# A change to a kernel

A Trainium2 kernel in Tile. Each change is traced through the code before it is run; then its result is given, and at the end why.

## The inputs

From the reference program:

~~~python
D_MODEL = 2048
BATCH = 1
SEQ = 256
DEPTH = 2
CTX_LEN = 256
GRID_W = 64
D_MIX = D_MODEL
HEAD_DIM = 128
ATTN_W = D_MIX // 2
N_HEADS = ATTN_W // HEAD_DIM
N_KV_HEADS = 2
GQA_GROUP = N_HEADS // N_KV_HEADS
KV_W = N_KV_HEADS * HEAD_DIM
POOL_W = D_MIX // 4
POOL_WINDOWS = (2, 4, 8, 16)
POOL_GROUPS = len(POOL_WINDOWS)
POOL_GC = POOL_W // POOL_GROUPS
FOURIER_W = D_MIX - ATTN_W - POOL_W
FOURIER_GROUPS = 4
FOURIER_GC = FOURIER_W // FOURIER_GROUPS
OFF_Q = 0
OFF_K = OFF_Q + ATTN_W
OFF_V = OFF_K + KV_W
OFF_POOL = OFF_V + KV_W
OFF_FOURIER = OFF_POOL + POOL_W
OFF_GATE = OFF_FOURIER + FOURIER_W
IN_W = OFF_GATE + D_MIX
Q_BLOCK = 128
ROPE_THETA = 10000.0
AXIS_ROT = HEAD_DIM // 2
EPS = 1e-6
DEPTH_2 = 1
D_MIX_2 = D_MODEL
GM_WIDTH = D_MIX_2 // 2
LRU_WIDTH = D_MIX_2 - GM_WIDTH
CHUNK = 128
GM_HEADS = 8
GM_HEAD_DIM = GM_WIDTH // GM_HEADS
LRU_HEADS = 8
LRU_BLOCK = LRU_WIDTH // LRU_HEADS
LRU_CONV = 4
LRU_C = 8.0
FFN_MULT = 3
D_FF = FFN_MULT * D_MODEL
def setup_inputs(seed=0):
    out = dict(first_inputs(seed))
    for name, value in second_inputs(seed + 1).items():
        if name != "x":
            out[name + "_2"] = value
    return out
def setup_inputs(seed=0):
    import zlib
    import numpy as np
    out = dict(_drawn_inputs(seed))
    spreads = {}
    factors = {'ctx': 3.182,
     'ada_b': 5.725,
     'norm_g': 8.0,
     'q_norm_g': 8.0,
     'k_norm_g': 8.0,
     'pool_scale': 8.0,
     'gm_v_g_2': 3.728,
     'gm_v_b_2': 21.489,
     'lru_ba_2': 24.499,
     'lru_bx_2': 8.0,
     'ffn_conv_b_2': 4.719}
    for name, (base, spread) in spreads.items():
        noise = np.random.default_rng([zlib.crc32(name.encode()), seed]).standard_normal(out[name].shape)
        drawn = base * np.exp(spread * noise) if base else spread * noise
        out[name] = __import__('jax').numpy.asarray(drawn.astype(out[name].dtype))
    for name, factor in factors.items():
        out[name] = (out[name] * factor).astype(out[name].dtype)
    return out
~~~

## The kernel

This version passes the check below. Parts that the changes do not touch are left out, as marked.

~~~python
from collections import deque
from contextlib import ExitStack, nullcontext
from functools import partial
import concourse.bass as bass
import concourse.tile as tile
from concourse import mybir
F32 = mybir.dt.float32
F32R = mybir.dt.float32r
AF = mybir.ActivationFunctionType
ALU = mybir.AluOpType
AX = mybir.AxisListType
PSUM = bass.MemoryType.PSUM
DRAM = bass.MemoryType.DRAM
P = 128
D = 2048
KT = D // P
NX = 256
NT = 512
IN_W = 4608
DFF = 6144
EPS = 1e-6
LN_EPS = 1e-5
WINDOWS = (2, 4, 8, 16)
def f(ap):
    return ap.bitcast(F32)
class Kern:
    def __init__(self, ctx, tc, a, out):
        self.tc, self.nc, self.a, self.out = tc, tc.nc, a, out
        self.pg = ctx.enter_context(tc.tile_pool(name="pg", bufs=1))
        self.ps = ctx.enter_context(tc.tile_pool(name="ps", bufs=1, space=PSUM))
        self.dr = ctx.enter_context(tc.tile_pool(name="dr", bufs=1, space=DRAM))
        self.q_slot = 0
        self.halves = {}
        self.queue, self.active = deque(), []
        self.slot, self.start_rate, self.start_acc, self.spent = 0, 0.5, 0.0, 0.0
        self.nacc = 0
        self.late = self.hot = False
    def A(self, name, dt=F32, shape=(P, 512)):
        return self.pg.tile(list(shape), dt, tag="A", bufs=48, name=name)
    def B(self, name, dt=F32, shape=(P, 512)):
        return self.pg.tile(list(shape), dt, tag="B", bufs=12, name=name)
    def C(self, name, dt=F32, shape=(P, 512)):
        return self.pg.tile(list(shape), dt, tag="C", bufs=8, name=name)
    def S(self, name, dt=F32, shape=(P, 512)):
        return self.pg.tile(list(shape), dt, tag="S", bufs=7, name=name)
    def half(self, name, i):
        if i % 2 == 0:
            self.halves[name] = self.C(name)
        return self.halves[name][:, (i % 2) * 256:(i % 2 + 1) * 256]
    def E(self, name, shape=(P, 512)):
        return self.pg.tile(list(shape), F32, tag="E", bufs=2, name=name)
    def one(self, name, shape, dt=F32, bufs=1):
        return self.pg.tile(list(shape), dt, tag=name, bufs=bufs, name=name)
    def small(self, name, shape):
        return self.pg.tile(list(shape), F32, tag="sm%d" % shape[-1], bufs=6 if shape[-1] < 64 else 2, name=name)
    BANKS = {"acc": 4, "misc": 3, "ada": 1}
    def bank(self, tag, name):
        return self.ps.tile([P, 512], F32, tag=tag, bufs=self.BANKS[tag], name=name)
    def accs(self, n, ring=None):
        if ring is None:
            ring = ["acc"] * 4 + (["ada"] if self.late else [])
        r = [self.bank(ring[(self.nacc + i) % len(ring)], "acc") for i in range(n)]
        self.nacc += n
        return r
    def misc(self, name="misc"):
        return self.bank("misc", name)
    def _issue(self, kind, src, nk, width):
        if kind == "page":
            raw = self.B("apage")
        else:
            raw = self.pg.tile([P, 1024], F32, tag="wraw", bufs=5, name="wraw")
        dst = raw[:, :width]
        if nk > 1:
            dst = dst.rearrange("p (k c) -> p k c", k=nk)
            src = src.rearrange("(k p) c -> p k c", p=P)
        self.nc.sync.dma_start(dst, src)
        return raw
    def _split(self, raw, width):
        hi = self.pg.tile([P, 1024], F32R, tag="whi", bufs=3, name="whi")
        lo = self.pg.tile([P, 1024], F32R, tag="wlo", bufs=3, name="wlo")
        with self.tc.high_priority() if self.hot else nullcontext():
            self.split(hi[:, :width], lo[:, :width], raw[:, :width])
        return hi, lo
    def execute(self, steps, ahead=3):
        plan = [r for st in steps for r in st[0]]
        ready = []
        p = nsplit = live = 0
        for reqs, fn in steps:
            n = len(reqs)
            if not n:
                fn()
                continue
            while len(ready) < min(len(plan), p + n + max(ahead, 2 * n)):
                ready.append(self._issue(*plan[len(ready)]))
            while nsplit < len(ready) and (plan[nsplit][0] != "w" or live < 3):
                if plan[nsplit][0] == "w":
                    ready[nsplit] = self._split(ready[nsplit], plan[nsplit][3])
# ... lines 98 to 104 left out
        self.flush()
    def defer(self, fn, *args):
        self.queue.append((fn, args))
    def rate(self, r):
        self.start_rate, self.start_acc = r, 0.0
    def _advance(self, item):
        try:
            item[0] = self.slot + next(item[1])
        except StopIteration:
            self.active.remove(item)
    def tick(self):
        self.slot += 1
        for item in list(self.active):
            if item[0] <= self.slot:
                self._advance(item)
        self.start_acc = min(self.start_acc + self.start_rate, 4.0)
        while self.start_acc >= 1.0 and self.queue and len(self.active) < 4:
            self.start_acc -= 1.0
            fn, args = self.queue.popleft()
            g = fn(*args)
            if g is not None:
# ... lines 126 to 128 left out
    def flush(self):
        self.until(lambda: not (self.queue or self.active))
    def until(self, cond):
        for _ in range(10000):
            if cond():
                return
            self.tick()
        raise RuntimeError("tasks that never end")
    def spend(self, us):
        self.spent += us
        while self.spent >= 1.25:
            self.spent -= 1.25
            self.tick()
    @staticmethod
    def mix_in(main, bg, first=0, per=1.0):
        out, bg, acc = [], list(bg), 0.0
        for i, st in enumerate(main):
            out.append(st)
            if i >= first:
                acc += per
                while acc >= 1.0 and bg:
                    out.append(bg.pop(0))
                    acc -= 1.0
        return out, bg
    def chunks(self, ncols, ks):
        kc = 1024 // ncols
        return [ks[i:i + kc] for i in range(0, len(ks), kc)]
    def req(self, w, c0, ncols, ch):
        return "w", w[ch[0] * P:(ch[-1] + 1) * P, c0:c0 + ncols], len(ch), len(ch) * ncols
    def mm3(self, out, lhi, llo, rhi, rlo, start, stop):
        mm = self.nc.tensor.matmul
        mm(out, lhi, rhi, start=start, stop=False)
        mm(out, lhi, rlo, start=False, stop=False)
        mm(out, llo, rhi, start=False, stop=stop)
    def proj_steps(self, w, c0, ncols, ks, body, merge):
        chs = self.chunks(ncols, ks)
        groups = [[ch] for ch in chs[:-merge]] + [chs[-merge:]]
        def step(i, chs, *ws):
            terms = [(k, kk * ncols, hi, lo) for ch, (hi, lo) in zip(chs, ws) for kk, k in enumerate(ch)]
            body(terms, i == 0, i == len(groups) - 1)
        return [([self.req(w, c0, ncols, ch) for ch in g], partial(step, i, g)) for i, g in enumerate(groups)]
    def proj_fm(self, w, c0, ncols, ks, hi, lo, n, evac, tags=None, merge=None):
        per = 512 // n
        nt = ncols // P
        banks = []
        def body(terms, first, last):
            if first:
                banks.extend(self.accs(nt // per, tags))
            for t in range(nt):
                b, i = divmod(t, per)
                dst = banks[b][:, i * n:(i + 1) * n]
                for x, (k, o, whi, wlo) in enumerate(terms):
                    cs = slice(o + t * P, o + (t + 1) * P)
                    self.mm3(dst, whi[:, cs], wlo[:, cs], hi(k), lo(k), first and x == 0 and i == 0,
                             last and x == len(terms) - 1 and i == per - 1)
                if last and i == per - 1:
                    evac(b, banks[b])
                self.spend(len(terms) * 3 * n / 2400.0)
        return self.proj_steps(w, c0, ncols, ks, body, merge or (2 if ncols == 1024 and tags is None else 1))
    def proj_tm(self, w, c0, ncols, ks, hi, lo, ntok, evac, tags=None, merge=None):
        nh = ncols // 512
        banks = []
        def body(terms, first, last):
            if first:
                banks.extend(self.accs(nh * ntok, tags))
            for h in range(nh):
                for t in range(ntok):
                    ps = banks[h * ntok + t]
                    for x, (k, o, whi, wlo) in enumerate(terms):
                        cs = slice(o + h * 512, o + (h + 1) * 512)
                        self.mm3(ps, hi(k)[:, t * P:(t + 1) * P], lo(k)[:, t * P:(t + 1) * P], whi[:, cs], wlo[:, cs],
                                 first and x == 0, last and x == len(terms) - 1)
                    if last:
                        evac(t, h, ps)
                    self.spend(len(terms) * 3 * 512 / 2400.0)
        return self.proj_steps(w, c0, ncols, ks, body, merge or (2 if ncols == 1024 and tags is None else 1))
    def split(self, hi, lo, src):
        self.nc.scalar.copy(hi, src)
        self.nc.vector.tensor_tensor(lo, src, f(hi), ALU.subtract)
    def ada_round(self, l, f0, n):
        w = self.a["ada_w"]
        kp = 512 // n
        kc = max(2, kp)
        st = {}
        def step(k0, *ws):
            nc = self.nc
            if k0 == 0:
                st["ps"] = self.bank("ada", "ada_ps")
            for kk in range(0, kc, 2):
                for j in range(4):
                    k = kk + j // 2
                    o = k % kp * n
                    nc.tensor.matmul(st["ps"][32 * j:32 * j + 32, :n], self.cstat[:, k0 + k, :],
                                     ws[k // kp * 2 + j % 2][:, o:o + n],
                                     start=k0 + kk == 0, stop=k0 + kk == KT - 2, tile_position=(0, 32 * j))
            if k0 + kc == KT:
                self.ada_sb = self.S("ada_sb")
                nc.scalar.copy(self.ada_sb[:, :n], st["ps"][:, :n])
        return [([("page", w[l, k * P:(k + kp) * P, c0:c0 + n], kp, 512)
                  for k in range(k0, k0 + kc, kp) for c0 in (f0, D + f0)], partial(step, k0)) for k0 in range(0, KT, kc)]
    def ada_finish(self, l, f0, n):
        nc = self.nc
        nb = n // P
        sb = self.ada_sb
        tp = self.misc("ada_t")
        for b in range(nb):
            nc.tensor.transpose(tp[:, b * P:(b + 1) * P], sb[:, b * P:(b + 1) * P], self.ident)
        tv = tp[:, :n].rearrange("p (b j m) -> p b j m", b=nb, m=32)
        ad = self.ad[l]
        t0 = f0 // P
        for i in range(2):
            s = slice(i * KT + t0, i * KT + t0 + nb)
            nc.vector.tensor_tensor(ad[:, s, :], tv[:, :, i, 0:2],
                                    self.adab[l][:, s].unsqueeze(2).to_broadcast([P, nb, 2]), ALU.add)
# ... lines 243 to 246 left out
    def ada_span(self, l, c0, nm):
        w = self.a["ada_w"]
        acc = []
        def step(k0, wt):
            nc = self.nc
            if k0 == 0:
                acc.append(self.E("acc0"))
                if nm == 2:
                    acc.append(self.bank("ada", "acc1"))
            for k in (k0, k0 + 1):
                x = wt[:, (k - k0) * 512:(k - k0 + 1) * 512]
                for m in range(nm):
                    cm = self.silu_c[:, m * 16 + k:m * 16 + k + 1]
                    if k == 0:
                        nc.vector.tensor_scalar(acc[m], x, cm, None, ALU.mult)
                    else:
                        nc.vector.scalar_tensor_tensor(acc[m], x, cm, acc[m], ALU.mult, ALU.add)
            if k0 == KT - 2:
                sums = []
                for m in range(nm):
                    sums.append(self.S("ada_acc"))
                    nc.scalar.copy(sums[m], acc[m])
                self.defer(self.ada_sum, l, c0, sums)
        return [([("raw", w[l, k * P:(k + 2) * P, c0:c0 + 512], 2, 1024)],
                 partial(step, k)) for k in range(0, KT, 2)]
    def ada_sum(self, l, c0, sums):
# ... lines 273 to 276 left out
        ps = self.misc("ada_ps")
# ... lines 278 to 288 left out
        t0 = c0 // P
        bias = self.adab[l][:, t0:t0 + 4].rearrange("p (j b) -> p b j", j=2)
        for m in range(nm):
            o = ad[:, t0:t0 + 4, m].rearrange("p (j b) -> p b j", j=2)
            nc.vector.tensor_tensor(o, tv[:, :, 2 * m:2 * m + 2, 0], bias, ALU.add)
        if 16 <= t0 < 32:
            ng = self.col("norm_g", l * 16 + t0 - 16, 4).unsqueeze(2).to_broadcast([P, 4, 2])
            nc.vector.scalar_tensor_tensor(self.gs[l][:, t0 - 16:t0 - 12, :], ad[:, t0:t0 + 4, :], 1.0, ng,
                                           ALU.add, ALU.mult)
    def col(self, name, i0=0, n=1):
        o = self.cmap[name] + i0
        return self.cols[:, o:o + n]
    def setup(self):
# ... lines 302 to 319 left out
        self.silu_c = th
        self.cstat = self.E("cstat", shape=(P, KT, 32))
        nc.vector.memset(self.cstat, 0.0)
        for m in range(2):
# ... lines 324 to 329 left out
    def columns(self, q, group):
        for _ in self.columns_later(q, group):
            pass
# ... lines 333 to 347 left out
    def dft_consts(self):
        nc, a = self.nc, self.a
        q = nc.gpsimd
        self.cn = self.C("cn", shape=(P, 2, 256))
        self.sn = self.C("sn", shape=(P, 2, 256))
        self.rcnt = self.one("rcnt", [P, 4, 16])
        self.ccsc = self.C("ccsc", shape=(P, 256))
        q.dma_start(self.ccsc, a["k_ccsc"])
        q.dma_start(self.rcnt, a["k_rcnt"].partition_broadcast(P))
        q.dma_start(self.cn, a["k_cn"].rearrange("(t p) m -> p t m", p=P))
        q.dma_start(self.sn, a["k_sn"].rearrange("(t p) m -> p t m", p=P))
    def setup_late(self):
# ... lines 360 to 370 left out
        for g in groups:
            self.defer(self.columns_later, q, g)
    def rope_consts(self, l):
        nc, a = self.nc, self.a
        q = nc.gpsimd
# ... lines 376 to 381 left out
        for n, sc in (("q", scale), ("k", 1.0)):
# ... lines 383 to 394 left out
            self.tab[n], self.gb[n] = t, g
    def mix_consts(self, l):
        nc, a = self.nc, self.a
        q = nc.gpsimd
# ... lines 399 to 415 left out
    def rstd_small(self, out, ss, n):
        nc = self.nc
        nc.vector.tensor_scalar(out, ss, 1.0 / n, EPS, ALU.mult, ALU.add)
        nc.gpsimd.tensor_tensor(out, out, self.nhalf[:, :out.shape[-1]], ALU.pow)
    def token_sums(self, sq, nt):
        s = self.misc("ssum")
        for t in range(nt):
            self.nc.tensor.matmul(s[:, t:t + 1], sq[:, t * P:(t + 1) * P], self.ones[:, 0:1], start=True, stop=True)
        return s[:, :nt]
    def rstd_col(self, sq, nt, n):
        s = self.token_sums(sq, nt)
        col = self.small("rs_col", (P, 4))[:, :nt]
        self.rstd_small(col, s, n)
        return col
    def rstd_tokens(self, sq, nt, n):
        return self.bcast_cols(self.rstd_col(sq, nt, n), nt)
    def bcast_cols(self, col, nt):
        nc = self.nc
        r = self.misc("rbc")
        for t in range(nt):
            b = self.small("bcw", (P, P))
            if t % 2:
                nc.scalar.activation(b, self.ident, AF.Copy, scale=col[:, t:t + 1])
            else:
                nc.vector.tensor_scalar(b, self.ident, col[:, t:t + 1], None, ALU.mult)
            nc.tensor.matmul(r[:, t * P:(t + 1) * P], self.ones, b, start=True, stop=True)
        return r
    def load_x(self):
        nc, a = self.nc, self.a
        xs = (a["x"][0], a["ctx"][0])
        ssp = self.one("ssp", [P, 4, 4])
        rs = self.one("rs0", [P, 4])
        xt = [[], [], [], []]
        for j in range(4):
            for t in range(4):
                x = self.A("xt")
                nc.sync.dma_start(x, xs[t // 2][(t % 2) * P:(t % 2 + 1) * P, j * 512:(j + 1) * 512])
                junk = self.S("junk")
                nc.scalar.activation(junk, x, AF.Square, accum_out=ssp[:, t, j:j + 1])
                xt[j].append(x)
        for k in range(KT):
            tp = self.misc("xT")
            for t in range(4):
                nc.tensor.transpose(tp[:, t * P:(t + 1) * P], xt[k // 4][t][:, k % 4 * P:(k % 4 + 1) * P], self.ident)
            self.xT.append(self.A("xT"))
            nc.vector.tensor_copy(self.xT[k], tp)
        ss = self.one("ss0", [P, 4])
        nc.vector.tensor_reduce(ss, ssp, axis=AX.X, op=ALU.add)
        self.rstd_small(rs, ss, D)
        rb = self.bcast_cols(rs, 4)
        self.rb0 = self.E("rb0")
        nc.scalar.copy(self.rb0, rb)
    def h_layer0(self, k):
        hi, lo = self.A("hhi", F32R), self.A("hlo", F32R)
        for m in range(2):
            s = slice(m * 256, (m + 1) * 256)
            self.modulate(0, k, m, self.rb0[:, s], hi[:, s], lo[:, s])
        self.h.append((hi, lo))
    def modulate(self, l, k, m, rb, hi, lo):
        nc = self.nc
        y = self.S("xn")
        sh = self.ad[l][:, k, m:m + 1]
        nc.vector.scalar_tensor_tensor(y[:, :256], self.xT[k][:, m * 256:(m + 1) * 256], self.gs[l][:, k, m:m + 1], rb,
                                       ALU.mult, ALU.mult)
        nc.scalar.activation(hi, y[:, :256], AF.Identity, bias=sh)
        nc.vector.scalar_tensor_tensor(lo, y[:, :256], sh, f(hi), ALU.add, ALU.subtract)
    def end_startup(self):
        self.hot = True
        self.in_order.__exit__(None, None, None)
    def spill_x(self, ks):
        if 0 in ks:
            self.xd = self.dr.tile([D, NT], F32, name="xd")
        dep = mybir.DependencyInfo(mybir.DependencyClass.Sync, mybir.DependencyReason.DATA)
        for k in ks:
            ins = self.nc.sync.dma_start(self.xd[k * P:(k + 1) * P, :], self.xT[k])
            self.tc.add_manual_dep(getattr(ins, "ins", ins), self.fin, dep, reason="after the startup's loads")
    def Q(self, name):
        return self.A(name) if self.l == 0 else self.B(name)
    def qk_post(self, n, t, y, nh):
        nc = self.nc
        w = nh * P
        z = self.S("qz")
        yv = y[:, :w].rearrange("p (h d) -> p h d", h=nh)
        zv = z[:, :w].rearrange("p (h d) -> p h d", h=nh)
        nc.scalar.activation(z[:, :w], y[:, :w], AF.Square)
        ss = self.small("qss", (P, 4))[:, :nh]
        nc.vector.tensor_reduce(ss, zv, axis=AX.X, op=ALU.add)
        rs = self.small("qrs", (P, 4))[:, :nh]
        self.rstd_small(rs, ss, P)
        nc.vector.tensor_tensor(yv, yv, rs.unsqueeze(2).to_broadcast([P, nh, P]), ALU.mult)
        if t >= 2:
            nc.gpsimd.tensor_tensor(yv, yv, self.gb[n].unsqueeze(1).to_broadcast([P, nh, P]), ALU.mult)
            return
        tab = self.tab[n]
        z5 = z[:, :w].rearrange("p (h x s i) -> p h x s i", h=nh, x=2, s=2)
        y5 = y[:, :w].rearrange("p (h x s i) -> p h x s i", h=nh, x=2, s=2)
        sv = tab[:, 1, t].rearrange("p (x s i) -> p x s i", x=2, s=2)
        for s in range(2):
            nc.vector.tensor_tensor(z5[:, :, :, s, :], y5[:, :, :, 1 - s, :],
                                    sv[:, :, s, :].unsqueeze(1).to_broadcast([P, nh, 2, 32]), ALU.mult)
        nc.vector.tensor_tensor(yv, yv, tab[:, 0, t].unsqueeze(1).to_broadcast([P, nh, P]), ALU.mult)
        nc.vector.tensor_tensor(y[:, :w], y[:, :w], z[:, :w], ALU.add)
    def evac_kv(self, t, ps):
        nc = self.nc
        y = self.Q("kq")
        nc.scalar.copy(y[:, 0:256], ps[:, 0:256])
        nc.scalar.copy(self.v[t // 2][:, t % 2, :], ps[:, 256:512])
        self.defer(self.k_tail, t, y)
    def k_tail(self, t, y):
        nc = self.nc
        self.qk_post("k", t, y, 2)
        yield 10
        tp = self.misc("kTp")
        for h in range(2):
            nc.tensor.transpose(tp[:, h * P:(h + 1) * P], y[:, h * P:(h + 1) * P], self.ident)
        for h in range(2):
            nc.scalar.copy(self.kT[h][:, t * P:(t + 1) * P], tp[:, h * P:(h + 1) * P])
        self.nk += 1
        self.q_slot = self.slot
    def evac_q(self, g, t, ps):
        y = self.Q("qq")
        self.nc.scalar.copy(y, ps)
        self.defer(self.q_tail, g, t, y)
    def q_tail(self, g, t, y):
        nc = self.nc
        self.qk_post("q", t, y, 4)
        yield 10
        tp = self.misc("qTp")
        for h in range(4):
            nc.tensor.transpose(tp[:, h * P:(h + 1) * P], y[:, h * P:(h + 1) * P], self.ident)
        qT = self.B("qT")
        nc.scalar.copy(qT, tp)
        self.qT[g, t] = qT
    def attention(self, g, t, h):
        nc = self.nc
        while (g, t) not in self.qT or self.nk < 4 or self.slot < self.q_slot + 2:
            yield 1
        k0, nk = (0, 512) if t < 2 else (256, 256)
        sc = self.misc("sc")
        nc.tensor.matmul(sc[:, :nk], self.qT[g, t][:, h * P:(h + 1) * P], self.kT[g][:, k0:k0 + nk], start=True, stop=True)
        mx = self.small("mx", (P, 1))
        nc.vector.tensor_reduce(mx, sc[:, :nk], axis=AX.X, op=ALU.max, negate=True)
# ... lines 558 to 560 left out
        rc = self.small("rc", (P, 1))
        nc.vector.reciprocal(rc, sm)
        nc.vector.tensor_scalar(p[:, :nk], p[:, :nk], rc, None, ALU.mult)
        yield 3
        tp = self.misc("pTp")
        for c in range(nk // P):
            nc.tensor.transpose(tp[:, c * P:(c + 1) * P], p[:, c * P:(c + 1) * P], self.ident)
        pT = self.S("pT")
        nc.scalar.copy(pT[:, :nk], tp[:, :nk])
        yield 2
        o = self.misc("pv")
        for c in range(nk // P):
            nc.tensor.matmul(o[:, :P], self.v[(k0 // P + c) // 2][:, c % 2, g * P:(g + 1) * P], pT[:, c * P:(c + 1) * P],
                             start=c == 0, stop=c == nk // P - 1)
        nc.vector.tensor_copy(self.mixed(g * 4 + h)[:, t * P:(t + 1) * P], o[:, :P])
    def pool_branch(self, gi, src, n):
        nc = self.nc
        us = []
        for s in range(n // 256):
            u = self.Q("pu")
            nc.gpsimd.memset(u[:, 0:8], 0.0)
            nc.gpsimd.memset(u[:, 264:272], 0.0)
            nc.scalar.copy(u[:, 8:264], src[:, s * 256:(s + 1) * 256])
            us.append(u)
        self.defer(self.pool_tail, gi, us, n)
    def pool_tail(self, gi, us, n):
        nc = self.nc
        win = WINDOWS[gi]
        res = self.S("pooled")
        for s, u in enumerate(us):
            cur, half = u, 1
            lo, hi = 0, 272
            while half < win:
                nw = self.S("pw_")
                a, b = (1, 0) if half == 1 else (half // 2, half // 2)
                lo, hi = lo + a, hi - b
                nc.gpsimd.tensor_tensor(nw[:, lo:hi], cur[:, lo - a:hi - a], cur[:, lo + b:hi + b], ALU.add)
                cur = nw
                half *= 2
            r = res[:, s * 256:(s + 1) * 256]
            nc.vector.scalar_tensor_tensor(r, cur[:, 8:264], 1.0 / win, u[:, 8:264], ALU.mult, ALU.subtract)
            for e, t in ((0, 0), (8, 248)):
                nc.vector.tensor_tensor(r[:, t:t + 8], cur[:, 8 + t:16 + t], self.rcnt[:, gi, e:e + 8], ALU.mult)
                nc.vector.tensor_tensor(r[:, t:t + 8], r[:, t:t + 8], u[:, 8 + t:16 + t], ALU.subtract)
        yield 10
        y = self.misc("poolmm")
        nc.tensor.matmul(y[:, :n], self.pw[:, gi, :], res[:, :n], start=True, stop=True)
        nc.scalar.activation(self.mixed(8 + gi)[:, :n], y[:, :n], AF.Copy, scale=self.col("pool_scale", self.l * 4 + gi))
    def fourier_branch(self, gi, src, n):
        u = self.mixed(12 + gi)
        self.nc.scalar.copy(u[:, :n], src)
        self.defer(self.fourier_tail, gi, u, n)
    def fourier_tail(self, gi, u, n):
        nc = self.nc
        yield 2
        for i in range(n // 256):
            zp = self.misc("fz")
            for t in range(2):
                nc.tensor.matmul(zp[:, t * 256:(t + 1) * 256], u[:, (i * 2 + t) * P:(i * 2 + t + 1) * P],
                                 self.ab[gi // 2][:, gi % 2, :], start=True, stop=True)
            z = self.S("fzs", shape=(P, 2, 256))
            nc.vector.tensor_copy(z.rearrange("p a b -> p (a b)"), zp)
            yield 3
            y = self.misc("fy")
            for t in range(2):
                nc.tensor.matmul(y[:, :256], z[:, t, 0:P], self.cn[:, t, :], start=t == 0, stop=False)
                nc.tensor.matmul(y[:, :256], z[:, t, P:2 * P], self.sn[:, t, :], start=False, stop=t == 1)
            nc.scalar.copy(self.mixed(12 + gi)[:, i * 256:(i + 1) * 256], y[:, :256])
    def gate(self, j, src, n):
        nc = self.nc
        t = self.S("th")
        nc.scalar.activation(t[:, :n], src, AF.Tanh, scale=0.5)
        nc.vector.scalar_tensor_tensor(t[:, :n], t[:, :n], 1.0, src, ALU.add, ALU.mult)
        m = self.mixed(j)[:, :n]
        nc.vector.scalar_tensor_tensor(m, t[:, :n], 0.5, m, ALU.mult, ALU.mult)
    def layer0(self):
        nc, a = self.nc, self.a
        w_in, w_out = a["w_in"][0], a["w_out"][0]
        self.nh = 0
        self.h, self.mix, self.qT, self.pr = [], [None] * KT, {}, {}
        def mixed(j):
            if self.mix[j] is None:
                self.mix[j] = self.A("mix")
            return self.mix[j]
        self.mixed = mixed
        hi = lambda k: self.h[k][0]
        lo = lambda k: self.h[k][1]
        ks = list(range(KT))
        fm = lambda c0, n, evac, **kw: self.proj_fm(w_in, c0, n, ks, hi, lo, NT, evac, **kw)
        pool = lambda b: (lambda t, ps: self.pool_branch(b + t, ps, NT))
        kvc, pc = self.chunks(512, ks), self.chunks(256, ks)
        kv = self.proj_tm(w_in, 1024, 512, ks, hi, lo, 4, lambda t, h, ps: self.evac_kv(t, ps))
        p01 = fm(1536, 256, pool(0), tags=["misc", "misc"])
        steps = []
        side, done = [], 0
        for size in [256] * 7 + [128] * 2:
            m, left = self.mix_in(self.ada_round(0, done * P, size), side[:-1], per=0.8)
            steps += m + left + side[-1:] + [([], partial(self.ada_finish, 0, done * P, size))]
            if done == 4:
                steps.append(([], partial(self.rope_consts, 0)))
            new = done + size // P
            steps += [([], partial(self.h_layer0, k)) for k in range(done, new)]
            side = [st for st, ch in list(zip(p01, pc)) + list(zip(kv, kvc)) if done <= ch[-1] < new]
            done = new
            if done == 12:
                steps.append(([], self.kv_alloc))
        ada = []
        for l, first, last in ((0, 4096, 6144), (1, 0, 4096)):
            for c0 in range(first, last, 512):
                ada += self.ada_span(l, c0, 2)
        for c0 in range(4096, 5120, 512):
            ada += self.ada_span(1, c0, 1)
        later = lambda fn, *args: ([], partial(self.defer, fn, *args))
        flush = [([], self.flush)]
        main = [([], partial(self.spill_x, range(16))), ([], self.end_startup), later(self.mix_consts, 0)] + side
        for g in range(2):
            main += self.proj_tm(w_in, g * 512, 512, ks, hi, lo, 4, lambda t, h, ps, g=g: self.evac_q(g, t, ps))
            main += [later(self.attention, g, t, h) for t in range(4) for h in range(4)]
        main.append(([], self.setup_late))
        main += fm(2048, 512, lambda t, ps: self.fourier_branch(t, ps, NT))
        main += fm(2048 - 256, 256, pool(2))
        order = list(range(8, 16)) + list(range(8))
        def prod(j):
            ph, pl = self.A("phi", F32R), self.A("plo", F32R)
            self.split(ph, pl, self.mix[j])
            self.pr[j] = (ph, pl)
        prods = [([], partial(prod, j)) for j in order]
        for g in (2, 3, 0, 1):
            if g == 0:
                main += flush
            gate = fm(2560 + g * 512, 512, lambda t, ps, g=g: self.gate(g * 4 + t, ps, NT))
            if g == 1:
                gate, _ = self.mix_in(gate, prods[:12], per=2.0)
            main += gate
        main += prods[12:]
        def reload(g):
            for k in range(g * 4, g * 4 + 4):
                self.xT[k] = self.A("xT")
                nc.gpsimd.dma_start(self.xT[k], self.xd[k * P:(k + 1) * P, :])
        def resid(k, ps, ms):
            xT = self.xT[k]
            for i, m in enumerate(ms):
                s = slice(m * 256, (m + 1) * 256)
                nc.vector.scalar_tensor_tensor(xT[:, s], ps[:, i * 256:(i + 1) * 256], self.ad[0][:, 32 + k, m:m + 1],
                                               xT[:, s], ALU.mult, ALU.add)
            if k == 0:
                self.sqa = self.E("sqa")
            s = slice(ms[0] * 256, (ms[-1] + 1) * 256)
            self.sum_sq(self.sqa[:, s], xT[:, s], k == 0)
        def evac(g, b, ps):
            resid(g * 4 + b, ps, (0, 1))
        def evac_half(m, b, ps):
            for j in range(2):
                resid(12 + b * 2 + j, ps[:, j * 256:(j + 1) * 256], (m,))
        for g in range(3):
            main.append(([], partial(reload, g)))
            main += self.proj_fm(w_out, g * 512, 512, order, lambda k: self.pr[k][0], lambda k: self.pr[k][1], NT,
                                 partial(evac, g))
            if g == 1:
                main += [([], partial(self.rope_consts, 1)), later(self.mix_consts, 1)]
        main.append(([], partial(reload, 3)))
        for m in (1, 0):
            s = slice(m * 256, (m + 1) * 256)
            main += self.proj_fm(w_out, 1536, 512, order, lambda k, s=s: self.pr[k][0][:, s],
                                 lambda k, s=s: self.pr[k][1][:, s], NX, partial(evac_half, m))
            main.append(later(self.h_layer1, m))
        n_proj = sum(1 for st in main if st[0]) - 12
        out, acc, done = [], 0.0, 0
        for st in main:
            out.append(st)
            if st[0]:
                acc += len(ada) / n_proj
                while done < len(ada) and done < acc:
                    out.append(ada[done])
                    done += 1
        return steps + out + ada[done:]
    def kv_alloc(self):
        self.kT = [self.B("kT") for _ in range(2)]
        self.v = [self.B("v", shape=(P, 2, 256)) for _ in range(2)]
        self.nk = 0
    def sum_sq(self, acc, x, first):
        nc = self.nc
        if first:
            nc.scalar.activation(acc, x, AF.Square)
            return
        n = x.shape[-1]
        sq = self.S("sqt")
        nc.scalar.activation(sq[:, :n], x, AF.Square)
        nc.gpsimd.tensor_tensor(acc, acc, sq[:, :n], ALU.add)
    def h_layer1(self, m):
        nc = self.nc
        s = slice(m * 256, (m + 1) * 256)
        yield 3
        col = self.rstd_col(self.sqa[:, s], 2, D)
        yield 2
        rb = self.bcast_cols(col, 2)
        for k in range(KT):
            self.modulate(1, k, m, rb[:, :256], self.pr[k][0][:, s], self.pr[k][1][:, s])
            if k % 2:
                yield 1
        self.nh += 1
    def begin_layer1(self):
        self.l = 1
        self.late = True
        self.qT = {}
        self.kv_alloc()
        self.mixed = lambda j: self.xT[j][:, 256:512]
        self.h = self.pr
    def layer1(self):
        nc, a = self.nc, self.a
        w_in, w_out = a["w_in"][1], a["w_out"][1]
        ks = list(range(KT))
        hi = lambda k: self.h[k][0][:, 0:256]
        lo = lambda k: self.h[k][1][:, 0:256]
        later = lambda fn, *args: ([], partial(self.defer, fn, *args))
        steps = [([], self.begin_layer1)]
        for m in (1, 0):
            sl = slice(m * 256, (m + 1) * 256)
            steps.append(([], lambda m=m: self.until(lambda: self.nh >= 2 - m)))
            steps += self.proj_tm(w_in, 1024, 512, ks, lambda k, s=sl: self.h[k][0][:, s], lambda k, s=sl: self.h[k][1][:, s],
                                  2, lambda t, h, ps, m=m: self.evac_kv(m * 2 + t, ps))
        main = []
        for g in range(2):
            main += self.proj_tm(w_in, g * 512, 512, ks, hi, lo, 2, lambda t, h, ps, g=g: self.evac_q(g, t, ps))
            main += [later(self.attention, g, t, h) for t in range(2) for h in range(4)]
        def evac_pf(b, ps):
            for j in range(2):
                i = b * 2 + j
                if i < 4:
                    self.pool_branch(i, ps[:, j * 256:(j + 1) * 256], NX)
                else:
                    self.fourier_branch(i - 4, ps[:, j * 256:(j + 1) * 256], NX)
        def evac_g(g, b, ps):
            for j in range(2):
                i = g * 8 + b * 2 + j
                self.gate(i, ps[:, j * 256:(j + 1) * 256], NX)
                self.split(self.h[i][0][:, 256:512], self.h[i][1][:, 256:512], self.mixed(i))
        main += self.proj_fm(w_in, 1536, 1024, ks, hi, lo, NX, evac_pf)
        for g in (1, 0):
            if g == 0:
                main.append(([], self.flush))
            main += self.proj_fm(w_in, 2560 + g * 1024, 1024, ks, hi, lo, NX, partial(evac_g, g))
        ada = []
        for c0 in range(5120, 6144, 512):
            ada += self.ada_span(1, c0, 1)
        main, ada = self.mix_in(main, ada, first=20, per=0.6)
        steps += main + ada
        order = list(range(8, 16)) + list(range(8))
        def evac(g, b, ps):
            for j in range(2):
                k = g * 8 + b * 2 + j
                x = self.xT[k][:, 0:256]
                nc.vector.scalar_tensor_tensor(x, ps[:, j * 256:(j + 1) * 256], self.ad[1][:, 32 + k, 0:1], x,
                                               ALU.mult, ALU.add)
                self.after_layer1(k)
        def begin_out():
            sq = self.E("sq1")
            self.sqx, self.sqy = sq[:, 0:256], sq[:, 256:512]
        steps += [([], begin_out), later(self.block2_consts)]
        for g in range(2):
            steps += self.proj_fm(w_out, g * 1024, 1024, order, lambda k: self.h[k][0][:, 256:512],
                                  lambda k: self.h[k][1][:, 256:512], NX, partial(evac, g))
        return steps
    def after_layer1(self, k):
        nc = self.nc
        x = self.xT[k][:, 0:256]
        fg = self.col("final_norm_g", k)
        nc.vector.tensor_scalar(self.xT[k][:, 256:512], x, fg, None, ALU.mult)
        self.sum_sq(self.sqx, x, k == 0)
        self.sum_sq(self.sqy, self.xT[k][:, 256:512], k == 0)
        h = self.S("h2")
        nc.vector.tensor_scalar(h[:, :256], self.xT[k][:, 256:512], self.col("norm1_g", k), None, ALU.mult)
        hi, lo = self.h[k]
        self.split(hi[:, 0:256], lo[:, 0:256], h[:, :256])
# ... lines 835 to 858 left out
    def block2_consts(self):
# ... lines 860 to 862 left out
        T = lambda n: self.one("spl_" + n, [P, 8])
# ... lines 864 to 912 left out
    def block2(self):
        nc, a = self.nc, self.a
        w_in, w_out = a["w_in_2"][0], a["w_out_2"][0]
        ks = list(range(KT))
        hi = lambda k: self.h[k][0][:, 0:256]
        lo = lambda k: self.h[k][1][:, 0:256]
        self.xr, self.yl, self.ym = [None] * 8, [None] * 8, [None] * 8
        self.vt, self.yh, self.h3 = {}, {}, []
        later = lambda fn, *args: ([], partial(self.defer, fn, *args))
        def begin():
            sqp = self.E("sqp")
            self.sqm, self.sql = sqp[:, 0:256], sqp[:, 256:512]
        steps = [([], self.flush), later(self.block2_rstd), later(begin), ([], partial(self.rate, 0.8))]
# ... lines 926 to 934 left out
        def begin_out():
            self.sq2 = self.E("sq2")[:, 0:256]
            self.x2d = self.dr.tile([NX, D], F32, name="x2d")
        steps.append(([], begin_out))
        def evac(g, b, ps):
            for j in range(2):
                self.resid2(g * 8 + b * 2 + j, ps[:, j * 256:(j + 1) * 256])
# ... lines 942 to 944 left out
        def end():
            yield 8
            rb = self.rstd_tokens(self.sq2, 2, D)
            self.r3b = self.E("r3b", shape=(P, 256))
            nc.vector.tensor_copy(self.r3b, rb[:, :256])
        steps.append(later(end))
        return steps
    def scaled(self, name, ps, r):
        x = self.S(name)
        self.nc.vector.tensor_tensor(x.rearrange("p (j t) -> p j t", j=2), ps.rearrange("p (j t) -> p j t", j=2),
                                     r.unsqueeze(1).to_broadcast([P, 2, 256]), ALU.mult)
        return x
    def lru_front(self, b, ps):
        x = self.scaled("xl", ps, self.r12b)
        for j in range(2):
            self.defer(self.lru_conv, b * 2 + j, x[:, j * 256:(j + 1) * 256])
    def lru_conv(self, i, x):
        nc = self.nc
        y = self.half("xr", i)
        cw = lambda w: self.col("lru_conv_w", w * 8 + i)
        nc.scalar.activation(y, x, AF.Identity, scale=cw(3), bias=self.col("lru_conv_b", i))
        for d in (1, 2, 3):
            nc.vector.scalar_tensor_tensor(y[:, d:], x[:, :256 - d], cw(3 - d), y[:, d:], ALU.mult, ALU.add)
        self.xr[i] = y
# ... lines 969 to 990 left out
    def lru_scan(self, i):
        nc = self.nc
        th, a, b = self.xT[i][:, 0:256], self.xT[8 + i][:, 0:256], self.xr[i]
        nc.scalar.activation(th, th, AF.Sqrt, scale=-1.0)
        nc.gpsimd.tensor_tensor(b, b, th, ALU.mult)
        nc.vector.tensor_tensor_scan(th, a, b, 0.0, ALU.mult, ALU.add)
    def lru_out(self, b, ps):
        g = self.scaled("gl", ps, self.r12b)
        self.nc.scalar.activation(g, g, AF.Gelu_apprx_tanh)
        for j in range(2):
            self.defer(self.lru_gate, b * 2 + j, g[:, j * 256:(j + 1) * 256])
    def lru_gate(self, i, g):
        nc = self.nc
        y = self.xT[i][:, 0:256]
        nc.vector.tensor_tensor(y, y, g, ALU.mult)
        self.yl[i] = y
        self.sum_sq(self.sql, y, i == 0)
    def evac_v(self, t, h, ps):
        nc = self.nc
        v = self.C("vt")
        nc.scalar.activation(v, ps, AF.Gelu_apprx_tanh, scale=self.r12[:, t:t + 1])
        self.vt[t, h] = v
    def layernorm_v(self, t):
        nc = self.nc
        st = self.small("bst", (P, 12))
# ... lines 1016 to 1027 left out
    def gm_out(self, b, ps):
        u = self.scaled("gu", ps, self.r12b)
        self.nc.scalar.activation(u, u, AF.Gelu_apprx_tanh)
        for j in range(2):
            self.gm_mix(b * 2 + j, u[:, j * 256:(j + 1) * 256])
# ... lines 1033 to 1068 left out
        hi, lo = t3[:, 0:256], t3[:, 256:512]
# ... lines 1070 to 1073 left out
    def spill_x2(self, j):
        nc = self.nc
        yield 3
        for t in range(2):
            tp = self.misc("x2t")
            for b in range(4):
                nc.tensor.transpose(tp[:, b * P:(b + 1) * P], self.xT[j * 4 + b][:, t * P:(t + 1) * P], self.ident)
            s = self.S("x2s")
            nc.scalar.copy(s, tp)
            nc.gpsimd.dma_start(self.x2d[t * P:(t + 1) * P, j * 512:(j + 1) * 512], s)
    def ffn_conv(self, i, ps):
        nc = self.nc
        xy = self.S("fxy")
        x, y = xy[:, 0:256], xy[:, 256:512]
        nc.vector.tensor_tensor(x, ps, self.r3b, ALU.mult)
        cw = lambda w: self.col("ffn_conv_w%d" % w, i)
        nc.scalar.activation(y, x, AF.Identity, scale=cw(2), bias=self.col("ffn_conv_b", i))
        for d in (1, 2):
            nc.vector.scalar_tensor_tensor(y[:, d:], x[:, :256 - d], cw(2 - d), y[:, d:], ALU.mult, ALU.add)
        return y
# ... lines 1094 to 1096 left out
        ks = list(range(KT))
        hi = lambda k: self.h3[k][0]
        lo = lambda k: self.h3[k][1]
# ... lines 1100 to 1102 left out
        def gate_tail(g, i, ps):
            y = self.ffn_conv(g * 8 + i, ps)
            ge[i] = self.half("ge", i)
            nc.scalar.activation(ge[i], y, AF.Gelu_apprx_tanh)
        def val_tail(g, i, ps):
            y = self.ffn_conv(48 + g * 8 + i, ps)
            nc.vector.tensor_tensor(y, y, ge[i], ALU.mult)
            t = self.A("act", F32R)
            self.split(t[:, 0:256], t[:, 256:512], y)
            act[g * 8 + i] = (t[:, 0:256], t[:, 256:512])
        def evac_gate(g, b, ps):
            for j in range(2):
                self.defer(gate_tail, g, b * 2 + j, ps[:, j * 256:(j + 1) * 256])
        def evac_val(g, b, ps):
            for j in range(2):
                self.defer(val_tail, g, b * 2 + j, ps[:, j * 256:(j + 1) * 256])
        steps = [([], partial(self.rate, 0.3))]
# ... lines 1120 to 1123 left out
        def begin_down():
            self.ssf = self.one("ssf", [P, 2, 4])
            for j in range(4):
                t = self.C("fg")
                nc.scalar.dma_start(t, a["final_g_2"][j * 512:(j + 1) * 512].partition_broadcast(P))
                fg.append(t)
            for t in range(2):
                for j in range(4):
                    r = self.B("x2r")
                    nc.gpsimd.dma_start(r, self.x2d[t * P:(t + 1) * P, j * 512:(j + 1) * 512])
                    res[t, j] = r
        steps.append(([], begin_down))
        def evac(j0, t, h, ps):
            j = j0 + h
            r = res[t, j]
            nc.vector.tensor_tensor(r, ps, r, ALU.add)
            junk = self.S("junk2")
            nc.scalar.activation(junk, r, AF.Square, accum_out=self.ssf[:, t, j:j + 1])
            (nc.vector if j == 3 else nc.gpsimd).tensor_tensor(r, r, fg[j], ALU.mult)
# ... lines 1143 to 1161 left out
    def run(self):
        self.l = 0
        self.xT = []
        E = mybir.EngineType
        self.in_order = self.tc.manual_schedule(engines={E.DVE, E.Pool})
        self.in_order.__enter__()
        self.setup()
        self.load_x()
        self.execute(self.layer0() + self.layer1() + self.block2() + self.ffn())
def build(tc, a, out):
    with ExitStack() as ctx:
        Kern(ctx, tc, a, out).run()
# ... lines 1174 to 1192 left out
        lo = np.clip(t - w // 2, 0, NX - 1)
        hi = np.clip(t + (w - w // 2) - 1, 0, NX - 1)
# ... lines 1195 to 1197 left out
_INS = ["x", "c", "ctx", "c_ctx", "ada_w", "ada_b", "norm_g", "w_in", "q_norm_g", "k_norm_g", "pool_w", "pool_scale",
# ... lines 1199 to 1202 left out
def kernel(**inputs):
# ... lines 1204 to 1210 left out
    for n, v in given.items():
        arrays[f"in_{n}_dram"] = v
        aps[n] = nc.dram_tensor(f"in_{n}_dram", v.shape, mybir.dt.from_np(v.dtype), kind="ExternalInput").ap()
    out = nc.dram_tensor("out_0_dram", (1, NX, D), F32, kind="ExternalOutput").ap()
# ... lines 1215 to 1219 left out
~~~

## The check

Each version is built for the chip and then run in the instruction-level simulator with its race detector on. The run must end, and the outputs must be finite and agree with the reference within bounds. A version can fail by a data race, a semaphore race, a deadlock, NaN or inf, wrong values, a read of memory that it has not written, or a refusal by the build. The simulator fills memory that was never written with NaN and refuses most reads of bytes that still belong to an earlier tile. Tile gives a tile its slot at its first write; tiles of one tag take their slots in the order in which the code first writes them, while other ready work may be reordered; a deadlock over slots is found when the kernel is built.

## Change 1, to the kernel above

~~~diff
--- before.py
+++ after.py
@@ -457,7 +457,7 @@
             tp = self.misc("xT")
             for t in range(4):
                 nc.tensor.transpose(tp[:, t * P:(t + 1) * P], xt[k // 4][t][:, k % 4 * P:(k % 4 + 1) * P], self.ident)
-            self.xT.append(self.A("xT"))
+            self.xT.append(self.A("xT") if k < 14 else self.C("xT"))
             nc.vector.tensor_copy(self.xT[k], tp)
         ss = self.one("ss0", [P, 4])
         nc.vector.tensor_reduce(ss, ssp, axis=AX.X, op=ALU.add)
@@ -515,6 +515,30 @@
                                     sv[:, :, s, :].unsqueeze(1).to_broadcast([P, nh, 2, 32]), ALU.mult)
         nc.vector.tensor_tensor(yv, yv, tab[:, 0, t].unsqueeze(1).to_broadcast([P, nh, P]), ALU.mult)
         nc.vector.tensor_tensor(y[:, :w], y[:, :w], z[:, :w], ALU.add)
+    def part_page(self, name, key, i, ps):
+        if i == 0:
+            self.parts[name, key] = self.mixed(12 + key) if name == "f" else self.Q(name)
+            self.nc.scalar.copy(self.parts[name, key], ps)
+        else:
+            y = self.parts[name, key]
+            self.nc.vector.tensor_tensor(y, ps, y, ALU.add)
+        return self.parts[name, key]
+    def part_kv(self, i, t, ps):
+        if i < 3:
+            self.part_page("kq", t, i, ps)
+            return
+        y = self.parts["kq", t]
+        self.nc.vector.tensor_tensor(y[:, 0:256], ps[:, 0:256], y[:, 0:256], ALU.add)
+        self.nc.vector.tensor_tensor(self.v[t // 2][:, t % 2, :], ps[:, 256:512], y[:, 256:512], ALU.add)
+        self.defer(self.k_tail, t, y)
+    def part_q(self, i, g, t, ps):
+        y = self.part_page("qq", (g, t), i, ps)
+        if i == 3:
+            self.defer(self.q_tail, g, t, y)
+    def part_fourier(self, i, gi, ps):
+        u = self.part_page("f", gi, i, ps)
+        if i == 3:
+            self.defer(self.fourier_tail, gi, u, NT)
     def evac_kv(self, t, ps):
         nc = self.nc
         y = self.Q("kq")
@@ -582,7 +606,7 @@
             nc.gpsimd.memset(u[:, 264:272], 0.0)
             nc.scalar.copy(u[:, 8:264], src[:, s * 256:(s + 1) * 256])
             us.append(u)
-        self.defer(self.pool_tail, gi, us, n)
+        self.queue.appendleft((self.pool_tail, (gi, us, n)))
     def pool_tail(self, gi, us, n):
         nc = self.nc
         win = WINDOWS[gi]
@@ -637,7 +661,7 @@
         nc, a = self.nc, self.a
         w_in, w_out = a["w_in"][0], a["w_out"][0]
         self.nh = 0
-        self.h, self.mix, self.qT, self.pr = [], [None] * KT, {}, {}
+        self.h, self.mix, self.qT, self.pr, self.parts = [], [None] * KT, {}, {}, {}
         def mixed(j):
             if self.mix[j] is None:
                 self.mix[j] = self.A("mix")
@@ -648,22 +672,29 @@
         ks = list(range(KT))
         fm = lambda c0, n, evac, **kw: self.proj_fm(w_in, c0, n, ks, hi, lo, NT, evac, **kw)
         pool = lambda b: (lambda t, ps: self.pool_branch(b + t, ps, NT))
-        kvc, pc = self.chunks(512, ks), self.chunks(256, ks)
-        kv = self.proj_tm(w_in, 1024, 512, ks, hi, lo, 4, lambda t, h, ps: self.evac_kv(t, ps))
         p01 = fm(1536, 256, pool(0), tags=["misc", "misc"])
-        steps = []
-        side, done = [], 0
-        for size in [256] * 7 + [128] * 2:
-            m, left = self.mix_in(self.ada_round(0, done * P, size), side[:-1], per=0.8)
-            steps += m + left + side[-1:] + [([], partial(self.ada_finish, 0, done * P, size))]
-            if done == 4:
-                steps.append(([], partial(self.rope_consts, 0)))
-            new = done + size // P
-            steps += [([], partial(self.h_layer0, k)) for k in range(done, new)]
-            side = [st for st, ch in list(zip(p01, pc)) + list(zip(kv, kvc)) if done <= ch[-1] < new]
-            done = new
-            if done == 12:
-                steps.append(([], self.kv_alloc))
+        def ada_chunk(f0, n, extra=()):
+            t0, nb = f0 // P, n // P
+            return (self.ada_round(0, f0, n) + [([], partial(self.ada_finish, 0, f0, n))]
+                    + [([], partial(self.h_layer0, k)) for k in range(t0, t0 + nb)] + list(extra))
+        def part(i):
+            ks = list(range(4 * i, 4 * i + 4))
+            st = self.proj_tm(w_in, 1024, 512, ks, hi, lo, 4, lambda t, h, ps: self.part_kv(i, t, ps))
+            for g in range(2):
+                st += self.proj_tm(w_in, g * 512, 512, ks, hi, lo, 4, lambda t, h, ps, g=g: self.part_q(i, g, t, ps))
+            return st + self.proj_fm(w_in, 2048, 512, ks, hi, lo, NT, partial(self.part_fourier, i)) + [p01[i]]
+        parts = [part(i) for i in range(4)]
+        steps = ada_chunk(0, 256)
+        m, left = self.mix_in(ada_chunk(256, 256), parts[0][:1], first=4, per=1.0)
+        steps += m + left + [([], partial(self.rope_consts, 0))]
+        bg = [ada_chunk(512, 256) + ada_chunk(768, 256),
+              [([], partial(self.spill_x, range(8)))] + ada_chunk(1024, 256) + ada_chunk(1280, 256),
+              [([], partial(self.spill_x, range(8, 12)))] + ada_chunk(1536, 256) + ada_chunk(1792, 128)
+              + ada_chunk(1920, 128)]
+        for i in range(3):
+            m, left = self.mix_in(parts[i][1 if i == 0 else 0:], bg[i], per=len(bg[i]) / (8.0 if i == 0 else 9.0))
+            steps += m + left
+        steps += [([], self.kv_alloc), ([], partial(self.spill_x, range(12, 16))), ([], self.end_startup)]
         ada = []
         for l, first, last in ((0, 4096, 6144), (1, 0, 4096)):
             for c0 in range(first, last, 512):
@@ -672,12 +703,9 @@
             ada += self.ada_span(1, c0, 1)
         later = lambda fn, *args: ([], partial(self.defer, fn, *args))
         flush = [([], self.flush)]
-        main = [([], partial(self.spill_x, range(16))), ([], self.end_startup), later(self.mix_consts, 0)] + side
-        for g in range(2):
-            main += self.proj_tm(w_in, g * 512, 512, ks, hi, lo, 4, lambda t, h, ps, g=g: self.evac_q(g, t, ps))
-            main += [later(self.attention, g, t, h) for t in range(4) for h in range(4)]
+        main = [later(self.mix_consts, 0)] + parts[3]
+        main += [later(self.attention, g, t, h) for g in range(2) for t in range(4) for h in range(4)]
         main.append(([], self.setup_late))
-        main += fm(2048, 512, lambda t, ps: self.fourier_branch(t, ps, NT))
         main += fm(2048 - 256, 256, pool(2))
         order = list(range(8, 16)) + list(range(8))
         def prod(j):
~~~

### Trace

1. Hunks in order.
 - `load_x`: xT 14 and 15 move from tag A (48 slots) to tag C (8 slots).
 - New `part_page`, `part_kv`, `part_q` and `part_fourier` accumulate four partial sums in SBUF pages: kq and qq through `Q` (tag A in layer 0), and fourier in `mixed(12+key)` (tag A).
 - `pool_branch`: `pool_tail` is pushed to the front of the queue.
 - `layer0`: gains the dict `self.parts`; the startup loop becomes `ada_chunk`, `part(i)` and `bg`; the spills are split into 0-7, 8-11 and 12-15; `kv_alloc` moves next to the last spill.
 - `main`: starts with `mix_consts` and `parts[3]`, then defers all 32 attentions at once; the separate q and fourier projections are gone.

2. Does `part(i)` compute the right sums? For i=0, `proj_tm` over ks [0..3] with 512 columns gives chunks [0,1] and [2,3], so two steps. A part has 2 kv + 4 q + 2 fourier + `p01[i]` = 9 steps. `body` sets start on its first group and calls evac on its last. `part_page` copies at i=0 and adds at i=1..3. `part_kv` at i=3 adds the last quarter, with v written straight from `ps[:, 256:512]` plus y. `i` and `g` are bound by the function argument and the default. The values are right.

3. Operand legality: `tensor_tensor(y, ps, y, ALU.add)` has one PSUM input, and the Trainium skill's PSUM page allows VectorE one. All pages are fp32 in SBUF. Legal.

4. Is h written before use? `parts[0][:1]` needs h0 and h1 and is inserted from bg index 4, after `ada_chunk(0, 256)`. Chunk [2,3] comes after `m + left`, where h2 and h3 are made. `parts[1]` needs h4..7, which all of `bg[0]` produced; `left` is appended in each case. Closed by `steps += m + left`.

5. PSUM: `p01` holds two misc banks from `p01[0]` to `p01[3]`, leaving one for `ada_t` and the tails. Each misc tile there is written and evacuated within one segment of code, so one bank suffices. Acc has four banks and every projection uses four.

6. Tag A. After `bg[0]`: xT 14, h 16, kq 4, qq 8, f 4 = 46. `spill_x(range(8))` leaves 38, and h8..11 bring 46. `spill_x(range(8, 12))` leaves 42; h12 and h13 bring 46, and h14 brings 48. h15 needs two more, while xT12 and xT13 are freed only by `spill_x(range(12, 16))`, later in the code. Is that a deadlock? Only DVE and Pool are held in code order. The spill is on the sync queue and depends on data already written and on `self.fin`, whose setting is left out. It writes no new tag A tile, so it can be scheduled before h15's `hi`. No cycle follows from the printed lines.

7. Tag A later: 32 h + 16 pages = 48 when `pool_branch` needs 4 pu; the 4 kq leave through `k_tail`, which takes no A slot. After the tails, 36 + mix 8, 9 + mix 0..3 + pu 4 + mix 10, 11 = 48. The front push makes the pool tails run before attention g=1 writes mix 4..7. It fits.

8. Does gate g=2 read mixed(10) after `pool_tail`? Each projection step spends 5.12 us, about 4.1 ticks. Pool(2) is queued near tick 53, starts within about 10 ticks and writes 10 ticks later; the gate evacuates near tick 83. Ordered.

9. The queue behind 32 attentions at once: what else waits in it? `ada_span` ends with `sums.append(self.S("ada_acc"))`, twice for nm=2, and `self.defer(self.ada_sum, l, c0, sums)`. Those S slots (`bufs=7`) are held until `ada_sum` runs, and `defer` appends at the back. How many spans can be pending?

10. `ada` has 12 spans of 8 steps plus 2 of 8 = 112. Main has 9 + 4 + 32 + 24 + 16 = 85 projection steps, so `n_proj` = 73 and 1.534 ada steps follow each. Spans complete after projection steps 5, 10, 15, 21 and 26. The attentions are deferred after step 9, so the sums of spans 2, 3, 4 and 5 all sit behind 32 of them.

11. When do the attentions drain? `start_rate` is 0.5 per tick and at most 4 are active. The k and q tails live 10 ticks each: 12 of them take three waves, to about tick 37; pool tails 0 and 1 and the fourier tails fill the slots to about 46. Attentions then start at about 0.5 per tick with pool tails 2 and 3 in front, so the 32nd starts at about tick 106 to 118. The flush comes at step 29, near tick 119. Span 4's sums come at step 21 (tick 86), when spans 2 and 3 are still waiting: 6 of 7 S slots are held. Span 5 at step 26 (tick 106) would make 8.

12. Was it so before? There, 16 attentions were deferred after g=0 and 16 after g=1, eight projection steps apart, with about 1.2 ada steps per projection step. The backlog stayed near what 33 ticks start, so fewer sums waited. The new grouping creates the pile-up.

13. Can the build get past one free S slot? Attention writes `pT = self.S("pT")` and holds it over `yield 2`. Its p tile is made in left-out lines, so its tag is not known. The gate needs `self.S("th")` too. With about three attentions interleaved, pT0, o0, pTp1, pT1 come in code order. If p is in S, pT0 waits for p1's slot, p1 is released by the transposes into pTp1, and pTp1 follows o0 in the misc order, which waits for pT0: a cycle. With span 5 also pending, 8 S tiles would be needed at once.

14. Can `ada_sum` jump ahead? It takes `self.misc("ada_ps")`, and misc tiles are first written in code order, behind the blocked attentions' misc tiles. Hence it cannot free the sums early.

15. Remaining places. B: kT 2, v 2, qT 8 = 12, as its 12 slots allow, and the ada pages end before. C: two xT until the last spill; `mix_consts` and `rope_consts` are left out. `kv_alloc` precedes the first write of v. E: `rb0` and `cstat` end before `acc0`.

16. Weighing: values, legality and orderings hold. The risks are slots: A at 50 with a later spill, which reordering resolves, and S, where deferred sums pile up behind 32 attentions. The second has a shown cycle if p is in S or if the fourth span comes in time, and both margins are narrow. The forecast is a deadlock over slots when the kernel is built, with a pass the next likely result.

Verdict before the run: it deadlocks (chance of passing: 42 in 100).

### Result

The version deadlocked.

~~~text
DeadlockException: Deadlock detected!
Tile pT_3872 (needed by I-3873, InstTensorCopy from kernel.py::593) is waiting for a slot of tag 'S' of pool 'pg' (bufs=7); all of that tag's slots are held by ada_acc_2817, ada_acc_2819, ada_acc_3328, ada_acc_3330, ada_acc_3832, ada_acc_3834, p_3820.
Tile acc1_4343 (needed by I-4345, InstTensorScalarPtr from kernel.py::261) is waiting for a slot of tag 'ada' of pool 'ps' (bufs=1); all of that tag's slots are held by acc1_3843.
Tile wraw_4415 (needed by I-4416, InstDMACopy from kernel.py::76) is waiting for a slot of tag 'wraw' (without tag= or offset=, a tile's tag is its name) of pool 'pg' (bufs=5); all of that tag's slots are held by wraw_4189, wraw_4262, wraw_4340, wraw_4358, wraw_4409.
If the tiles on a line above must be live at the same time, raise bufs= for their tag or give some of them another tag.
  line 1243, in kernel: with tile.TileContext(nc) as tc:
~~~

## Trying a fix

Steps 9 to 14 found this fault: the six `ada_acc` tiles are three spans' deferred sums, and with `p_3820` they fill tag S (`bufs=7`), so `pT_3872` starves. The `acc1_4343` and `wraw_4415` waits follow. Layer 0's sums must pass the attentions.

~~~diff
--- before.py
+++ after.py
@@ -267,5 +267,8 @@
                     sums.append(self.S("ada_acc"))
                     nc.scalar.copy(sums[m], acc[m])
-                self.defer(self.ada_sum, l, c0, sums)
+                if l == 0:
+                    self.queue.appendleft((self.ada_sum, (l, c0, sums)))
+                else:
+                    self.defer(self.ada_sum, l, c0, sums)
         return [([("raw", w[l, k * P:(k + 2) * P, c0:c0 + 512], 2, 1024)],
                  partial(step, k)) for k in range(0, KT, 2)]
~~~

Spans 1 to 4 belong to layer 0, so their sums now start at the next free task place. Only span 5, at step 26, can wait before the flush at step 29: two S slots, beside at most four attentions. Layer 1's sums stay behind `columns_later`, whose data they may need. Remaining risks are the window tiles of `pool_tail` in S, a slightly later `pool_tail` before its gate, and a hidden fault later in tag A or C. A pass is likelier than not. Chance of passing: 73 in 100.

The patched version passed the check.

The run confirms that tag S no longer deadlocks; the patched version was not run on a chip. The patch cures the fault: layer 0's `ada_sum` is now written ahead of the attentions still in the queue, so its slots come free without them. In exchange, those attentions, and a `pool_tail` that has not yet started, come later in the code. That layer 1's sums need `columns_later` is a guess at left-out lines. They are still appended at the back, so a longer batch could hold them in the same way.

## Why change 1 failed

The stated slot behaviour decides the case: a tile takes its slot at its first write, and the tiles of one tag are first written in code order. The queued sums keep their slots until the `ada_sum` that reads them has run, and `ada_sum` takes a misc tile (`self.misc("ada_ps")`) that comes in code order after the misc tiles of the attentions started well before it, as the blocked one here was. When one of those attentions waits for a slot of S, `ada_sum` cannot pass it, however ready its data is.

Before the change, 16 attentions were deferred after each q group, with about 1.24 ada steps per projection step, so fewer sums waited behind them.

On a chip. The build stops while the instructions are being ordered, so no program exists and nothing reaches a chip.

The trace in hindsight. Two statements are false, without effect on the verdict. Step 5's "every projection uses four" does not hold for `pool(2)`, whose 256 columns take two acc banks, nor for `p01`, which takes two misc banks. Step 4's "bg index 4" names the wrong list: `first=4` counts the steps of `ada_chunk(256, 256)`, which `mix_in` takes as `main`. Steps 9 to 11 decided it: the spacing of the spans and "6 of 7 S slots are held" match the message.

Step 13 guessed that p is in S, its lines being left out; the message settles that, and the cycle it drew fits. The alternative with a fourth waiting span was not needed: three sufficed.

Step 6's doubt, A at 50 with a later spill, rested partly on left-out `self.fin`; the message shows no stall on A, and the patched version keeps that layout and passes. Steps 11 and 12 use estimated ticks, with `tick` partly left out.

To carry over. When a change defers a long batch of tasks at once, count the tiles held by results queued behind it, add the tiles of that tag that the tasks active at once can hold, and, where the sum exceeds the slots, check that freeing them needs no tile that comes later in another tag's order than a tile whose write waits for those slots.
